# A change to a kernel

A Trainium2 kernel in raw Bass. Each change is traced through the code before it is run; then its result is given, and at the end why.

## The inputs

From the reference program:

~~~python
D_MODEL = 1024
BATCH = 1
SEQ = 512
DEPTH = 2
GRID_W = 64
N_MIXERS = 2
NA_HEADS = 16
NA_HEAD_DIM = D_MODEL // NA_HEADS
NA_KH = 8
NA_KW = 16
DA_HEADS = 8
DA_HEAD_DIM = D_MODEL // (2 * DA_HEADS)
Q_BLOCK = 128
T5_BUCKETS = 32
T5_MAX_DIST = 128
D_FF = 2816
CONV_WIDTH = 3
PLE_DIM = 256
N_NORMS = 5
N_A_LAYERS = (DEPTH + 1) // 2
N_B_LAYERS = DEPTH // 2
EPS = 1e-6
DEPTH_2 = 1
CHUNK = 64
HEAD_DIM = 64
N_MIX_HEADS = D_MODEL // HEAD_DIM
MLA_HEADS = N_MIX_HEADS // 4
RWKV_HEADS = (N_MIX_HEADS - MLA_HEADS) // 2
GDN_HEADS = N_MIX_HEADS - MLA_HEADS - RWKV_HEADS
RWKV_WIDTH = RWKV_HEADS * HEAD_DIM
MLA_WIDTH = MLA_HEADS * HEAD_DIM
GDN_WIDTH = GDN_HEADS * HEAD_DIM
MIX_WIDTH = RWKV_WIDTH + MLA_WIDTH + GDN_WIDTH
RWKV_DECAY_LORA = 64
RWKV_ICLR_LORA = 64
RWKV_GATE_LORA = 128
RWKV_GN_EPS = 64e-5
MLA_NOPE_DIM = 64
MLA_ROPE_DIM = 32
MLA_QK_DIM = MLA_NOPE_DIM + MLA_ROPE_DIM
MLA_V_DIM = HEAD_DIM
MLA_Q_LORA = 256
MLA_KV_LORA = 128
ROPE_BASE = 10000.0
def setup_inputs(seed=0):
    out = dict(first_inputs(seed))
    for name, value in second_inputs(seed + 1).items():
        if name != "x":
            out[name + "_2"] = value
    return out
def setup_inputs(seed=0):
    import zlib
    import numpy as np
    out = dict(_drawn_inputs(seed))
    spreads = {}
    factors = {'t5_table': 3.665,
     'ffn_conv_b': 3.503,
     'rwkv_w2_2': 8.0,
     'rwkv_a0_2': 8.0,
     'rwkv_k_k_2': 2.976,
     'rwkv_k_a_2': 2.774,
     'rwkv_gn_g_2': 8.0,
     'rwkv_gn_b_2': 53.357,
     'mla_q_norm_g_2': 8.0,
     'mla_w_uq_2': 2.777,
     'mla_kv_norm_g_2': 8.0,
     'mla_q_qk_g_2': 8.0,
     'mla_k_qk_g_2': 8.0,
     'gdn_o_norm_g_2': 7.171,
     'ln_ffn_g_2': 4.636,
     'rwkv_r_k_2': 2.807}
    for name, (base, spread) in spreads.items():
        noise = np.random.default_rng([zlib.crc32(name.encode()), seed]).standard_normal(out[name].shape)
        drawn = base * np.exp(spread * noise) if base else spread * noise
        out[name] = jnp.asarray(drawn.astype(out[name].dtype))
    for name, factor in factors.items():
        out[name] = (out[name] * factor).astype(out[name].dtype)
    return out
~~~

## The kernel

This version passes the check below. Parts that the changes do not touch are left out, as marked.

~~~python
import math
from collections import namedtuple
from contextlib import ExitStack
import numpy as np
import concourse.bass as bass
from concourse import mybir
F32 = mybir.dt.float32
F32R = mybir.dt.float32r
I32 = mybir.dt.int32
ALU = mybir.AluOpType
ACT = mybir.ActivationFunctionType
AX = mybir.AxisListType
LN_EXP = "natural_log_exp_and_others"
P = 128
S = 512
TT = S // P
D = 1024
DT = D // P
GRID_W, GRID_H = 64, 8
NA_HEADS, NA_KH, NA_KW = 16, 8, 16
QC = 16
NB = GRID_W // QC
# ... lines 23 to 29 left out
FT = FF // P
PLE_T = 2
FF2_T = 32
# ... lines 33 to 40 left out
BLK = 8
RING = 4
SLOTS = 4
FIRST = 3
# ... lines 45 to 48 left out
PARAMS = {}
# ... lines 50 to 57 left out
        PARAMS[name] = at
# ... lines 59 to 129 left out
class Program:
    def __init__(self, nc, ctx, dram):
        self.nc, self.dram = nc, dram
        self.sb = lambda name, shape, dt=F32: ctx.enter_context(nc.sbuf_tensor(name, shape, dt))
        with ExitStack() as under:
            self.qk_hi = under.enter_context(nc.sbuf_tensor("qk_hi", [P, 4, S], F32R))
        self.X = self.sb("X", [P, DT, S])
        self.H = self.sb("H", [P, DT, S])
        self.rstd = self.sb("rstd", [P, S])
        self.ring = self.sb("ring", [P, RING, BLK * P])
        self.par = self.sb("par", [P, N_PARAMS])
        self.const = self.sb("const", [P, N_CONSTS])
        self.ring_full = [ctx.enter_context(nc.semaphore(f"ring_full{i}")) for i in range(RING)]
        self.chunk_split = ctx.enter_context(nc.semaphore("chunk_split"))
# ... lines 144 to 146 left out
        self.chunk_done = ctx.enter_context(nc.semaphore("chunk_done"))
        self.g = 0
    def c(self, name, rows=slice(0, P)):
        at, n = CONSTS[name]
        return self.const[rows, at:at + n]
    def p(self, name, j=0, rows=slice(0, P)):
        return self.par[rows, PARAMS[name] + j:PARAMS[name] + j + 1]
    def refill(self, sp, n, after=0):
        w = self.dram["weights"]
        g0 = self.g + after
# ... lines 157 to 167 left out
class Stage:
    def __init__(self, prog, name):
        self.k, self.name, self.sems = prog, name, {}
    def __enter__(self):
        self.ctx = ExitStack()
# ... lines 173 to 181 left out
    def sem(self, name):
        self.sems[name] = self.k.nc.alloc_semaphore(f"{self.name}_{name}")
        return self.sems[name]
    def sb(self, name, shape, dt=F32):
        return self.ctx.enter_context(self.k.nc.sbuf_tensor(f"{self.name}_{name}", shape, dt))
# ... lines 187 to 195 stand in the diff
            self.w_hi = st.sb("w_hi", [P, slots, BLK * P], F32R)
            self.w_lo = st.sb("w_lo", [P, slots, BLK * P], F32R)
            self.r_hi = st.sb("r_hi", [P, rhs_slots or rhs_tiles, S], F32R)
# ... lines 199 to 205 stand in the diff
        return self.r_lo[:, n, :] if n < self.rhs_slots else self.more[n - self.rhs_slots][1]
    def round_chunk(self, act, turn, c):
        k, g = self.k, self.g0 + c
        act.wait_ge(k.ring_full[g % RING], turn * 16 + 16 * (g // RING + 1))
        if c >= self.slots:
            act.wait_ge(k.chunk_done, turn * RING + (g - self.slots + 1))
        act.activation(self.w_hi[:, c % self.slots, :], k.ring[:, g % RING, :], ACT.Copy).then_inc(self.w_rounded, 1)
    def split_chunk(self, dve, turn, c):
        k, g = self.k, self.g0 + c
        dve.wait_ge(self.w_rounded, turn * RING + (c + 1 - self.done_ahead))
        dve.tensor_tensor(self.w_lo[:, c % self.slots, :], k.ring[:, g % RING, :], self.w_hi[:, c % self.slots, :].bitcast(F32),
                          ALU.subtract).then_inc(k.chunk_split, 1)
    def round_rhs(self, act, src, slot):
        act.activation(self.hi(slot), src, ACT.Copy).then_inc(self.rhs_rounded, 1)
    def split_rhs(self, dve, src, slot, ready):
        dve.wait_ge(self.rhs_rounded, ready)
        dve.tensor_tensor(self.lo(slot), src, self.hi(slot).bitcast(F32),
                          ALU.subtract).then_inc(self.rhs_split, 1)
    def multiply(self, pe, psum, c, block, rhs_slot, start, stop):
        cols = slice(block * P, block * P + P)
        hi, lo = self.w_hi[:, c % self.slots, cols], self.w_lo[:, c % self.slots, cols]
        pe.matmul(psum, hi, self.hi(rhs_slot), start=start, stop=False)
        pe.matmul(psum, hi, self.lo(rhs_slot), start=False, stop=False)
        return pe.matmul(psum, lo, self.hi(rhs_slot), start=False, stop=stop)
def linker(eng, sem):
    count = [0]
    def link(ins):
        ins.then_inc(sem, 1)
        count[0] += 1
        eng.wait_ge(sem, count[0])
    return link
def load_weights(k, sp, g):
    sp.dma_start(k.ring[:, g, :], k.dram["weights"][g, :, :]).then_inc(k.ring_full[g], 16)
def load_start(k, sp):
    load_weights(k, sp, 0)
    for j in range(DT):
# ... lines 242 to 306 stand in the diff
        with eng.Fori(0, full // step) as turn:
# ... lines 308 to 333 stand in the diff
        if c >= ahead:
            split(0, c + SLOTS)
    with eng.Fori(0, n // RING - 2) as turn:
        for c in range(RING, 2 * RING):
            step(turn, c)
# ... lines 339 to 344 left out
def down_steps(eng, n, rhs, split, more=0, between=None):
    loops = n // RING - 2
# ... lines 347 to 355 left out
    for c in range((loops + 1) * RING, n):
        if c + 2 < n:
            rhs(0, c + 2)
        if c + SLOTS < n + more:
            split(0, c + SLOTS)
# ... lines 361 to 532 stand in the diff
    def evacuation(st, bank, tile_done, bank_free):
        gate, conv, gelu, value = (k.H[:, 2 * n:2 * n + 2, :] for n in range(4))
        step, gelu_done, mid_done = (st.sem(f"ffn{layer}_{n}") for n in ("step", "gelu_done", "mid_done"))
        def begin(dve):
            dve.sem_inc(mid_done, 2)
            dve.sem_inc(step, 1)
        def vector(dve, turn, j):
# ... lines 540 to 543 left out
            if j % 2:
                dve.tensor_tensor(value[:, b, :], bank(j), k.rstd[:, :], ALU.mult).then_inc(bank_free, 1)
# ... lines 546 to 567 left out
        def mid_ready(act, turn, c):
            act.wait_ge(mid_done, turn * 4 + (c + 3))
# ... lines 570 to 577 left out
def neighborhood(k, st, sp_, banks, sb, rhs, out):
    KEYS = GRID_H * KC
    PAIRS = NA_HEADS // 2
# ... lines 581 to 584 left out
    bias = sb("bias", [P, 4, NB, KEYS])
# ... lines 586 to 589 left out
    acc = banks[:, 0:3, :]
# ... lines 591 to 599 left out
    g0 = k.g
# ... lines 601 to 680 left out
        for _ in range(5):
# ... lines 682 to 707 left out
        last = PAIRS - 1
# ... lines 709 to 714 left out
        chunk((2, last), middle=lambda: scores(last, 1))
# ... lines 716 to 733 left out
        def split(c):
            sp_.split_chunk(dve, 0, c)
# ... lines 736 to 815 left out
        last = PAIRS - 1
# ... lines 817 to 882 left out
        last = PAIRS - 1
# ... lines 884 to 911 left out
    sq, ms = k.H[:, 4:6, :], k.H[:, 6:8, :]
# ... lines 913 to 916 left out
    acc = banks[:, 0:3, :]
# ... lines 918 to 921 left out
     halved, mixed, turned, t_free, weighed, o_out, squared, summed, ms_out, rs_done, normed, out_rounded, out_split, x_kept, qk_rounded, qk_split) = (st.sem(f"da_{n}") for n in (
         "x_squared", "gathered", "x_summed", "lned", "rstd_done", "evacuated", "lam_loaded", "prep", "lam_exped", "scored", "added",
         "maxed", "exped", "inverted", "halved", "mixed", "turned", "t_free", "weighed", "o_out", "squared", "summed", "ms_out",
         "rs_done", "normed", "out_rounded", "out_split", "x_kept", "qk_rounded", "qk_split"))
    rel_loaded = [st.sem(f"da_rel_loaded{n}") for n in range(2)]
    g0 = k.g + at
    def bank(c):
        return o_ps if c == FIRST else acc[:, c % 3, :]
# ... lines 930 to 933 left out
        first = blocks_before(n - 1) // DT if n else 0
# ... lines 935 to 1065 left out
        def split(c):
            sp_.split_chunk(dve, 0, at + c)
# ... lines 1068 to 1232 left out
    def round_x(act, j):
        act.activation(sp_.hi(rhs[j]), k.X[:, j, :], ACT.Copy, scale=k.p("g10", j)).then_inc(sp_.rhs_rounded, 1)
    def square_x(act, j):
        act.activation(k.H[:, j, :], k.X[:, j, :], ACT.Square).then_inc(x_squared, 1)
    def lo_x(dve, j):
        dve.wait_ge(sp_.rhs_rounded, rhs_at + j + 1)
        dve.scalar_tensor_tensor(out=sp_.lo(rhs[j]), in0=k.X[:, j, :], scalar=k.p("g10", j), in1=sp_.hi(rhs[j]).bitcast(F32),
                                 op0=ALU.mult, op1=ALU.subtract).then_inc(sp_.rhs_split, 1)
    def gather_x(dve, j):
        dve.wait_ge(x_squared, 2 * j + 2)
        dve.tensor_tensor(k.H[:, 2 * j, :], k.H[:, 2 * j, :], k.H[:, 2 * j + 1, :], ALU.add).then_inc(gathered, 1)
# ... lines 1244 to 1246 left out
AHEAD = 2
IN_SLOTS = 3
# ... lines 1249 to 1257 left out
    mid = sb("mid", [P, FT, S])
    proj_a = sb("proj_a", [P, 4, S])
    proj_b = mid[:, 4:8, :]
    pre, gate, prod = mid[:, 8:10, :], mid[:, 10:12, :], mid[:, 12:14, :]
# ... lines 1262 to 1265 left out
    g0 = k.g
    down_bank = [4, 5, 6, 7, 0, 1, 2, 3]
# ... lines 1268 to 1274 left out
    def out(o):
        return banks[:, down_bank[o], :]
    def chunk_done(eng, c):
        eng.wait_ge(k.chunk_done, g0 + c + 1)
    def up_done(eng, turn, j):
        eng.wait_ge(k.chunk_done, turn * 4 + (g0 + UP + j + 1))
    def out_done(eng, o):
        if o < DT - 1:
            eng.wait_ge(s["tile_done"], o + 1)
        else:
            chunk_done(eng, PB - 1)
# ... lines 1286 to 1292 left out
    ev = ffn_in_out(k, layer, mid)(st, up_bank, up_done, s["bank_free"])
    def sync(sp, pt_free=None, buffers_free=None):
        if pt_free:
            pt_free(sp)
        sp.dma_start(pt[:, :, :], k.dram["pT"][layer].rearrange("(t p) s -> p t s", p=P)).then_inc(s["pt_loaded"], 16)
        att.sync(sp, buffers_free) if buffers_free else att.sync(sp)
        k.refill(sp, GATE + DT - WO + (AHEAD + 1 if layer else 0), WO)
# ... lines 1300 to 1331 left out
        def up(turn, j, free=True, between=None):
# ... lines 1333 to 1340 left out
        def down(turn, c, start=False, stop=False):
# ... lines 1342 to 1348 left out
                    mm.then_inc(s["tile_done"], 1)
# ... lines 1350 to 1367 left out
        up(0, 3, free=False, between=lambda: mean_square(7, 1))
        up(0, 4, free=False)
        up(0, 5, free=False)
# ... lines 1371 to 1377 left out
        loops = (FT - 1) // RING - 1
# ... lines 1379 to 1523 left out
                    dve.tensor_tensor(k.X[:, j, :], k.X[:, j, :], m[:, j, :], ALU.add).then_inc(s["added"], 1)
# ... lines 1525 to 1529 left out
                dve.tensor_tensor(k.H[:, 0, :], k.H[:, 0, :], k.H[:, j, :], ALU.add).then_inc(s["gathered"], 1)
# ... lines 1531 to 1540 left out
        dve.sem_inc(s["bank_free"], 4)
# ... lines 1542 to 1596 left out
    def gpsimd(pool):
        ev.gpsimd(pool)
# ... lines 1599 to 1606 left out
        sp_ = Splitter(k, st, DT, DT + 2)
# ... lines 1608 to 1632 left out
            def _(sp):
                tail0.sync(sp)
                tail1.sync(sp, tail0.pt_free, tail0.buffers_free)
            @block.tensor
            def _(pe):
                tail0.tensor(pe)
                tail1.tensor(pe)
            @block.vector
            def _(dve):
                tail0.vector(dve)
                tail1.vector(dve)
            @block.scalar
            def _(act):
                tail0.scalar(act)
                tail1.scalar(act)
            @block.gpsimd
            def _(pool):
                tail0.gpsimd(pool)
                tail1.gpsimd(pool)
# ... lines 1652 to 1657 left out
class Ahead:
    def __init__(self, k, st, sp_, banks):
        self.k, self.sp_, self.banks = k, sp_, banks
        self.squared, self.gathered, self.summed, self.lned, self.rstd_done = (
            st.sem(f"ahead_{n}") for n in ("squared", "gathered", "summed", "lned", "rstd_done"))
        self.ctx = ExitStack()
    def place(self):
        k = self.k
        with ExitStack() as ctx:
            def sb(name, shape, dt=F32R):
                return ctx.enter_context(k.nc.sbuf_tensor(f"ahead_{name}", shape, dt))
            sb("under", [P, HYBRID_WORDS - LAYER_WORDS], F32)
            self.r_hi = sb("r_hi", [P, DT, S])
            self.w_hi, self.w_lo = (sb(name, [P, IN_SLOTS, BLK * P]) for name in ("w_hi", "w_lo"))
            self.r_lo = sb("r_lo", [P, DT, S])
# ... lines 1673 to 1675 left out
    def round_x(self, act, j):
        act.activation(self.r_hi[:, j, :], self.k.X[:, j, :], ACT.Copy, scale=self.k.p("ln_mix", j)).then_inc(self.sp_.rhs_rounded, 1)
    def square_x(self, act, j):
        act.activation(self.k.H[:, j, :], self.k.X[:, j, :], ACT.Square).then_inc(self.squared, 1)
    def lo_x(self, dve, j):
        dve.wait_ge(self.sp_.rhs_rounded, 2 * LAYER_RHS + j + 1)
        dve.scalar_tensor_tensor(out=self.r_lo[:, j, :], in0=self.k.X[:, j, :], scalar=self.k.p("ln_mix", j),
                                 in1=self.r_hi[:, j, :].bitcast(F32), op0=ALU.mult, op1=ALU.subtract).then_inc(self.sp_.rhs_split, 1)
    def gather_x(self, dve, j):
        dve.wait_ge(self.squared, j + 1)
        if j > 1:
            dve.wait_ge(self.gathered, j - 1)
        dve.tensor_tensor(self.k.H[:, 0, :], self.k.H[:, 0, :], self.k.H[:, j, :], ALU.add).then_inc(self.gathered, 1)
    def tensor(self, pe, pre_done):
        k, sp_ = self.k, self.sp_
# ... lines 1691 to 1702 left out
    def scalar(self, act, gate_added):
# ... lines 1704 to 1708 left out
        act.wait_ge(self.summed, 1)
        act.activation(k.rstd[:, :], self.banks[:, 6, :], ACT.Ln, scale=1.0 / D, bias=k.eps[:, 0:1]).then_inc(self.lned, 1)
        act.wait_ge(self.lned, 1)
        act.activation(k.rstd[:, :], k.rstd[:, :], ACT.Exp, scale=-0.5).then_inc(self.rstd_done, 1)
    def vector(self, dve):
        k, c = self.k, 2 * LAYER_CHUNKS + AHEAD
        dve.wait_ge(self.sp_.w_rounded, c + 1)
        dve.tensor_tensor(self.w_lo[:, AHEAD % IN_SLOTS, :], k.ring[:, c % RING, :], self.w_hi[:, AHEAD % IN_SLOTS, :].bitcast(F32),
                          ALU.subtract).then_inc(k.chunk_split, 1)
# ... lines 1718 to 1720 left out
def mixer_inputs(k, ahead, pi, kr, bi, ki, pc, rows2, cols):
    order = in2_order()
# ... lines 1723 to 1729 stand in the diff
        omm = st.sb("omm", [P, 11])
        omka = st.sb("omka", [P, MIX_T])
# ... lines 1732 to 1744 left out
        g0 = k.g
# ... lines 1746 to 1751 left out
        with k.nc.Block() as block:
            @block.sync
            def _(sp):
                k.refill(sp, IN_T - AHEAD - 1, AHEAD + 1)
            @block.tensor
            def _(pe):
# ... lines 1758 to 1927 left out
                        dve.sem_inc(s["bank_free"], 1)
                    else:
                        dve.tensor_tensor(pi[:, order[c], :], acc[:, c % 4, :], k.rstd[:, :], ALU.mult).then_inc(s["bank_free"], 1)
# ... lines 1931 to 2019 left out
def chunk_operators(k, pi, bi, kr, ki, mt, n0, pc, el, rows, cols):
# ... lines 2021 to 2023 left out
    PAIRS = 2 * MIX_T
# ... lines 2025 to 2038 left out
        ps = st.ps("ps", [P, 8, S])
# ... lines 2040 to 2050 left out
        def bank(i, n):
            if i == 0 and n < 6:
                n = (n + 4) % 6
            return SETUP[((0, 9, 20, 31, 42, 51)[i] + n) % 3]
# ... lines 2055 to 2609 left out
        self.ms = ms
# ... lines 2611 to 2616 left out
    def c(self, name, rows=slice(0, P)):
        at, n = MLA_CONSTS[name]
        return self.mc[rows, at:at + n]
def recurrence(k, mt, n0, qt, y0, pi, la):
# ... lines 2621 to 2623 left out
    with Stage(k, "rec") as st:
# ... lines 2625 to 2627 left out
        ready, stepped, y_done, added = (st.sem(n) for n in ("ready", "stepped", "y_done", "added"))
        loaded, weights_loaded, squared, scaled, silued, gq_done, trig, chain, sin_done, summed = (st.sem(n) for n in (
            "loaded", "weights_loaded", "squared", "scaled", "silued", "gq_done", "trig", "chain", "sin_done", "summed"))
        with k.nc.Block() as block:
# ... lines 2632 to 2693 left out
            def _(dve):
# ... lines 2695 to 2717 left out
                dve.tensor_scalar(la.gq, k.par[:, at:at + 2], MLA_QK ** -0.5, None, ALU.mult).then_inc(gq_done, 1)
# ... lines 2719 to 2725 left out
                dve.wait_ge(added, 2 * NCH)
# ... lines 2727 to 2729 left out
C3 = TWO_PI - C1 - C2
ROUND = 1.5 * 2 ** 23
# ... lines 2732 to 2738 stand in the diff
        ms = la.ms
        vt = st.sb("vt", [P, TT, 256])
        t2 = st.sb("t2", [P, 2, S])
        nmax, tot, inv = (st.sb(n, [P, 2, 2]) for n in ("nmax", "tot", "inv"))
        names = ("mean_done", "squared", "var_done", "ln_done", "rs_done", "o_mid", "o_done", "out_done", "a_ps", "a_out", "qk_sq", "v_ps", "v_out",
                 "cos_done", "sin_times", "roped", "normed", "scored", "masked", "maxed", "exped", "inverted", "w_done", "turned", "et_out",
                 "weighed", "tile_a", "tile_b", "added", "lat_ln", "lat_rs")
        s = {n: st.sem(n) for n in names}
# ... lines 2747 to 2755 left out
        misc = pi[r32, MISC, :]
        s_ps, t_ps, o_ps = a[:, 0:2, :], a[:, 2:4, :], ms[:, 1:3, :]
# ... lines 2758 to 2763 stand in the diff
            return a[:, 1 + w % 3, :]
# ... lines 2765 to 2771 stand in the diff
                    pe.wait_ge(s["squared"], w + 1)
                    if w >= 3:
                        pe.wait_ge(s["ln_done"], w - 2)
                    pe.matmul(sc(w), k.c("heads"), sq[order[w]], start=True, stop=True).then_inc(s["var_done"], 1)
                def up(u):
# ... lines 2777 to 2839 left out
                        mm.then_inc(s["tile_b"], 1)
# ... lines 2841 to 2918 left out
                out_b(5, 3)
                for m in range(7):
# ... lines 2921 to 2926 stand in the diff
                    act.wait_ge(s["var_done"], w + 1)
                    if w < 6:
                        n = order[w]
                        eps = 1 if n < MIX_T else 0
                        act.activation(sq[n], sc(w), ACT.Ln, scale=1.0 / 64, bias=k.eps[:, eps:eps + 1]).then_inc(s["ln_done"], 1)
# ... lines 2932 to 2937 left out
                    act.activation(nrs[at], sc(w), ACT.Ln, scale=1.0 / MLA_QK, bias=k.eps[:, 0:1]).then_inc(s["ln_done"], 1)
# ... lines 2939 to 2942 left out
                def head_square(n):
                    src = (q + key[0:2] + [misc])[n]
                    dst = nsq[n] if n < 5 else nsq[5][r32, :]
# ... lines 2946 to 3028 left out
                for n in range(2 * TT):
# ... lines 3030 to 3032 left out
                    if n in (1, 2, 3):
                        sp_.round_chunk(act, 0, n + 2)
                    elif n in (5, 6):
# ... lines 3036 to 3043 stand in the diff
                def evacuate(u):
                    dve.wait_ge(s["a_ps"], u + 1)
                    dst = (q + key)[u - 3]
                    dve.tensor_tensor(dst, va(u), la.rs_q if u < 6 else la.rs_kv, ALU.mult).then_inc(s["a_out"], 1)
# ... lines 3048 to 3059 left out
                    dve.tensor_tensor(sq[n], y[n], gate, ALU.mult).then_inc(s["out_done"], 1)
# ... lines 3061 to 3092 left out
                    dve.tensor_tensor(k.X[:, m, :], k.X[:, m, :], acc[m % 2], ALU.add).then_inc(s["added"], 1)
# ... lines 3094 to 3136 left out
                for n in range(2 * TT):
# ... lines 3138 to 3143 left out
                    if n in (1, 2, 3):
                        sp_.split_chunk(dve, 0, n + 2)
                    elif n in (5, 6):
                        sp_.split_chunk(dve, 0, n + 1)
# ... lines 3148 to 3182 stand in the diff
        pi = sb("pi", [P, IN_T, S])
        bi = sb("bi", [P, MIX_T, S])
        kr = sb("kr", [P, MIX_T, TT, 2, P])
# ... lines 3186 to 3188 left out
        with ExitStack() as ctx2:
            def sb2(name, shape):
                return ctx2.enter_context(k.nc.sbuf_tensor(name, shape, F32))
# ... lines 3192 to 3194 left out
            mixer_inputs(k, ahead, pi, kr, bi, ki, pc, rows2, cols)
            ahead.ctx.close()
            mt, n0 = sb2("mt", [P, 2 * MIX_T, NCH, CHUNK]), sb2("n0", [P, 2 * MIX_T, NCH, CHUNK])
            rows = [pi[:, R_WA, :], pi[:, R_G, :], rows2]
# ... lines 3199 to 3208 stand in the diff
        k.eps = k.sb("eps", [P, 4])
        with Stage(k, "eps") as st:
            with nc.Block() as block:
                @block.vector
                def _(dve):
                    for j, v in enumerate((EPS, GN_EPS, -math.pi / 2, 0.0)):
                        dve.memset(k.eps[:, j:j + 1], v)
        with ExitStack() as both:
            banks = both.enter_context(nc.psum_tensor("l_banks", [P, 8, S], F32))
            ahead = layers(k, banks)
# ... lines 3219 to 3279 left out
    first = np.clip(query - NA_KW // 2, 0, GRID_W - NA_KW)
# ... lines 3281 to 3307 left out
    dram = {n: nc.dram_tensor(n, a.shape, mybir.dt.from_np(a.dtype), kind="ExternalInput").ap()
            for n, a in arrays.items()}
    dram["outT"] = nc.dram_tensor("outT", (D, S), F32, kind="ExternalOutput").ap()
# ... lines 3311 to 3313 left out
~~~

## The check

Each version is built for the chip and then run in the instruction-level simulator with its race detector on. The run must end, and the outputs must be finite and agree with the reference within bounds. A version can fail by a data race, a semaphore race, a deadlock, NaN or inf, wrong values, a read of memory that it has not written, or a refusal by the build. The simulator fills memory that was never written with NaN and refuses most reads of bytes that still belong to an earlier tile.

## Change 1, to the kernel above

~~~diff
--- before.py
+++ after.py
@@ -187,9 +187,9 @@
     def ps(self, name, shape):
         return self.ctx.enter_context(self.k.nc.psum_tensor(f"{self.name}_{name}", shape, F32))
 class Splitter:
-    def __init__(self, k, st, rhs_tiles, rhs_slots=None, slots=SLOTS, ahead=None):
+    def __init__(self, k, st, rhs_tiles, rhs_slots=None, slots=SLOTS, ahead=None, done_ahead=0, prefix=""):
         self.k, self.g0, self.rhs_slots, self.slots = k, k.g, rhs_slots or rhs_tiles, slots
-        self.done_ahead = AHEAD + 1 if ahead else 0
+        self.done_ahead = done_ahead
         if ahead:
             self.w_hi, self.w_lo, self.r_hi, self.r_lo = ahead.w_hi, ahead.w_lo, ahead.r_hi, ahead.r_lo
         else:
@@ -199,7 +199,7 @@
             self.r_lo = st.sb("r_lo", [P, rhs_slots or rhs_tiles, S], F32R)
         self.more = []
         self.w_rounded, self.rhs_rounded, self.rhs_split = (
-            st.sem(n) for n in ("w_rounded", "rhs_rounded", "rhs_split"))
+            st.sem(prefix + n) for n in ("w_rounded", "rhs_rounded", "rhs_split"))
     def hi(self, n):
         return self.r_hi[:, n, :] if n < self.rhs_slots else self.more[n - self.rhs_slots][0]
     def lo(self, n):
@@ -242,65 +242,6 @@
         sp.dma_start(k.X[:, j, :], k.dram["xT"][j * P:j * P + P, :]).then_inc(k.x_loaded[j], 16)
     for g in range(1, RING):
         load_weights(k, sp, g)
-def keep_busy(pe, k, bank, n):
-    for _ in range(n):
-        pe.matmul(bank, k.c("ones"), k.const[:, 0:S], start=True, stop=True)
-class Front:
-    def __init__(self, k, st, splitter, rhs=None, pre=None, ms=None):
-        self.k, self.s, self.rhs, self.pre = k, splitter, rhs, pre
-        if pre:
-            self.ms = ms if ms is not None else st.ps("ms", [P, 2, S])
-            self.squared, self.gathered, self.summed, self.lned, self.rstd_done = (
-                st.sem(n) for n in ("squared", "gathered", "summed", "lned", "rstd_done"))
-    def scalar(self, act):
-        k, s = self.k, self.s
-        s.round_chunk(act, 0, 0)
-        for j in range(DT):
-            if self.pre:
-                act.activation(s.r_hi[:, j, :], k.X[:, j, :], ACT.Copy, scale=k.p(self.pre, j)).then_inc(s.rhs_rounded, 1)
-            else:
-                s.round_rhs(act, self.rhs[:, j, :], j)
-        for c in range(1, s.slots):
-            s.round_chunk(act, 0, c)
-        if self.pre:
-            for j in range(DT):
-                act.activation(k.H[:, j, :], k.X[:, j, :], ACT.Square).then_inc(self.squared, 1)
-    def scalar_rstd(self, act):
-        k = self.k
-        if self.pre:
-            act.preload_act_table_set(LN_EXP)
-            act.wait_ge(self.summed, 1)
-            act.activation(k.rstd[:, :], self.ms[:, 1, :], ACT.Ln, scale=1.0 / D, bias=k.eps[:, 0:1]).then_inc(self.lned, 1)
-            act.wait_ge(self.lned, 1)
-            act.activation(k.rstd[:, :], k.rstd[:, :], ACT.Exp, scale=-0.5).then_inc(self.rstd_done, 1)
-    def vector(self, dve):
-        k, s = self.k, self.s
-        s.split_chunk(dve, 0, 0)
-        for j in range(DT):
-            if self.pre:
-                dve.wait_ge(s.rhs_rounded, j + 1)
-                dve.scalar_tensor_tensor(out=s.r_lo[:, j, :], in0=k.X[:, j, :], scalar=k.p(self.pre, j),
-                                         in1=s.r_hi[:, j, :].bitcast(F32), op0=ALU.mult,
-                                         op1=ALU.subtract).then_inc(s.rhs_split, 1)
-            else:
-                s.split_rhs(dve, self.rhs[:, j, :], j, j + 1)
-        s.split_chunk(dve, 0, 1)
-        s.split_chunk(dve, 0, 2)
-        if self.pre:
-            for j in range(1, DT):
-                dve.wait_ge(self.squared, j + 1)
-                if j > 1:
-                    dve.wait_ge(self.gathered, j - 1)
-                dve.tensor_tensor(k.H[:, 0, :], k.H[:, 0, :], k.H[:, j, :], ALU.add).then_inc(self.gathered, 1)
-        if s.slots > 3:
-            s.split_chunk(dve, 0, 3)
-    def vector_rstd(self, dve):
-        if self.pre:
-            dve.wait_ge(self.rstd_done, 1)
-    def tensor_after(self, pe):
-        if self.pre:
-            pe.wait_ge(self.gathered, DT - 1)
-            pe.matmul(self.ms[:, 1, :], self.k.c("ones"), self.k.H[:, 0, :], start=True, stop=True).then_inc(self.summed, 1)
 def turns(eng, n, step=4):
     full = n // step * step
     if full:
@@ -308,26 +249,6 @@
             yield turn * step, step
     if n > full:
         yield full, n - full
-def slots_ahead(eng, n, split, step=None, first=None):
-    loops = max((n - SLOTS) // RING - 1, 0)
-    if first:
-        first(eng)
-    for c in range(min(RING, n)):
-        if step:
-            step(0, c)
-        if c + SLOTS < n:
-            split(0, c + SLOTS)
-    if loops:
-        with eng.Fori(0, loops) as turn:
-            for c in range(RING, 2 * RING):
-                if step:
-                    step(turn, c)
-                split(turn, c + SLOTS)
-    for c in range((loops + 1) * RING, n):
-        if step:
-            step(0, c)
-        if c + SLOTS < n:
-            split(0, c + SLOTS)
 def up_steps(eng, n, split, step, rhs, ahead=0):
     for c in range(RING):
         step(0, c)
@@ -361,172 +282,6 @@
 class Evacuation:
     def __init__(self, vector=None, scalar=None, gpsimd=None, begin=None, mid_ready=None):
         self.vector, self.scalar, self.gpsimd, self.begin, self.mid_ready = vector, scalar, gpsimd, begin, mid_ready
-def project(k, name, n_tiles, rhs, evacuation, pre=None):
-    with Stage(k, name) as st:
-        sp_ = Splitter(k, st, DT)
-        front = Front(k, st, sp_, rhs, pre)
-        acc = st.ps("acc", [P, 4, S])
-        bank_free = st.sem("bank_free")
-        g0 = k.g
-        def tile_done(eng, turn, j):
-            eng.wait_ge(k.chunk_done, turn * 4 + (g0 + j + 1))
-        ev = evacuation(st, lambda j: acc[:, j % 4, :], tile_done, bank_free)
-        with k.nc.Block() as block:
-            @block.sync
-            def _(sp):
-                k.refill(sp, n_tiles)
-            @block.tensor
-            def _(pe):
-                def tile(turn, j, first=False, between=None):
-                    pe.wait_ge(bank_free, turn * 4 + (j + 1))
-                    pe.wait_ge(k.chunk_split, turn * 4 + (g0 + j + 1))
-                    for b in range(DT):
-                        if first:
-                            pe.wait_ge(sp_.rhs_split, b + 1)
-                        mm = sp_.multiply(pe, acc[:, j % 4, :], j, b, b, b == 0, b == DT - 1)
-                        if between and b == DT // 2:
-                            between(pe)
-                    mm.then_inc(k.chunk_done, 1)
-                if g0:
-                    keep_busy(pe, k, acc[:, 3, :], 4)
-                for j in range(4):
-                    tile(0, j, first=j == 0)
-                    if j == 1:
-                        front.tensor_after(pe)
-                with pe.Fori(0, n_tiles // 4 - 1) as turn:
-                    for j in range(4):
-                        tile(turn, j + 4)
-                for j in range(n_tiles // 4 * 4, n_tiles):
-                    tile(0, j)
-            @block.vector
-            def _(dve):
-                if ev.begin:
-                    ev.begin(dve)
-                dve.sem_inc(bank_free, 4)
-                front.vector(dve)
-                slots_ahead(dve, n_tiles, lambda turn, c: sp_.split_chunk(dve, turn, c),
-                          ev.vector and (lambda turn, j: ev.vector(dve, turn, j)), front.vector_rstd)
-            @block.scalar
-            def _(act):
-                if not pre:
-                    act.preload_act_table_set(LN_EXP)
-                front.scalar(act)
-                slots_ahead(act, n_tiles, lambda turn, c: sp_.round_chunk(act, turn, c),
-                          ev.scalar and (lambda turn, j: ev.scalar(act, turn, j)), front.scalar_rstd)
-            if ev.gpsimd:
-                @block.gpsimd
-                def _(pool):
-                    ev.gpsimd(pool)
-        k.g += n_tiles
-def up_down(k, name, n_up, n_down, evacuation, mid, pre):
-    with Stage(k, name) as st:
-        sp_ = Splitter(k, st, DT, DT + 2)
-        banks = st.ps("banks", [P, 8, S])
-        front = Front(k, st, sp_, None, pre, banks[:, 6:8, :])
-        bank_free, tile_done, added, stored = (st.sem(n) for n in ("bank_free", "tile_done", "added", "stored"))
-        g0, g1 = k.g, k.g + n_up
-        down_bank = [4, 5, 6, 7, 0, 1, 2, 3]
-        def bank(j):
-            return banks[:, j % 4, :]
-        def out(o):
-            return banks[:, down_bank[o], :]
-        def up_done(eng, turn, j):
-            eng.wait_ge(k.chunk_done, turn * 4 + (g0 + j + 1))
-        def out_done(eng, o):
-            if o < DT - 1:
-                eng.wait_ge(tile_done, o + 1)
-            else:
-                eng.wait_ge(k.chunk_done, g1 + n_down)
-        ev = evacuation(st, bank, up_done, bank_free)
-        with k.nc.Block() as block:
-            @block.sync
-            def _(sp):
-                k.refill(sp, n_up + n_down)
-                for o in range(DT):
-                    sp.wait_ge(added, o + 1)
-                    sp.dma_start(k.dram["outT"][o * P:o * P + P, :], k.X[:, o, :]).then_inc(stored, 16)
-                sp.wait_ge(stored, 16 * DT)
-            @block.tensor
-            def _(pe):
-                def up(turn, j, first=False):
-                    pe.wait_ge(bank_free, turn * 4 + (j + 1))
-                    pe.wait_ge(k.chunk_split, turn * 4 + (g0 + j + 1))
-                    for b in range(DT):
-                        if first:
-                            pe.wait_ge(sp_.rhs_split, b + 1)
-                        mm = sp_.multiply(pe, bank(j), j, b, b, b == 0, b == DT - 1)
-                    mm.then_inc(k.chunk_done, 1)
-                def down(turn, c, start=False, stop=False):
-                    pe.wait_ge(sp_.rhs_split, turn * RING + (DT + c + 1))
-                    pe.wait_ge(k.chunk_split, turn * RING + (g1 + c + 1))
-                    for o in range(DT):
-                        if start and o >= 4:
-                            pe.wait_ge(bank_free, n_up + o - 3)
-                        mm = sp_.multiply(pe, out(o), n_up + c, o, DT + c % 2, start, stop)
-                        if stop and o < DT - 1:
-                            mm.then_inc(tile_done, 1)
-                    mm.then_inc(k.chunk_done, 1)
-                keep_busy(pe, k, banks[:, 3, :], 4)
-                for j in range(8):
-                    up(0, j, first=j == 0)
-                    if j == 1:
-                        front.tensor_after(pe)
-                with pe.Fori(0, n_up // 4 - 2) as turn:
-                    for j in range(8, 12):
-                        up(turn, j)
-                for c in range(RING):
-                    down(0, c, start=c == 0)
-                loops = (n_down - 1) // RING - 1
-                with pe.Fori(0, loops) as turn:
-                    for c in range(RING, 2 * RING):
-                        down(turn, c)
-                for c in range((loops + 1) * RING, n_down):
-                    down(0, c, stop=c == n_down - 1)
-            @block.vector
-            def _(dve):
-                if ev.begin:
-                    ev.begin(dve)
-                dve.sem_inc(bank_free, 4)
-                front.vector(dve)
-                front.vector_rstd(dve)
-                def rhs(turn, c):
-                    sp_.split_rhs(dve, mid[:, turn * RING + c, :], DT + c % 2, turn * RING + (DT + c + 1))
-                up_steps(dve, n_up, lambda turn, c: sp_.split_chunk(dve, turn, c), lambda turn, j: ev.vector(dve, turn, j),
-                         rhs)
-                down_steps(dve, n_down, rhs, lambda turn, c: sp_.split_chunk(dve, turn, n_up + c))
-                for o in range(DT):
-                    out_done(dve, o)
-                    dve.tensor_tensor(k.X[:, o, :], k.X[:, o, :], out(o), ALU.add).then_inc(added, 1)
-            @block.scalar
-            def _(act):
-                front.scalar(act)
-                front.scalar_rstd(act)
-                def rhs(turn, c):
-                    if c >= 2:
-                        act.wait_ge(k.chunk_done, turn * RING + (g1 + c - 1))
-                    ev.mid_ready(act, turn, c)
-                    sp_.round_rhs(act, mid[:, turn * RING + c, :], DT + c % 2)
-                up_steps(act, n_up, lambda turn, c: sp_.round_chunk(act, turn, c), lambda turn, j: ev.scalar(act, turn, j),
-                         rhs)
-                down_steps(act, n_down, rhs, lambda turn, c: sp_.round_chunk(act, turn, n_up + c))
-        k.g += n_up + n_down
-def scaled_out(k, dst, scales=None):
-    def evacuation(st, bank, tile_done, bank_free):
-        def vector(dve, turn, j):
-            tile_done(dve, turn, j)
-            scale = 1.0 if scales is None else k.par[:, bass.ds(turn * 4 + (j + PARAMS[scales]), 1)]
-            dve.scalar_tensor_tensor(out=dst[:, turn * 4 + j, :], in0=bank(j), scalar=scale,
-                                     in1=k.rstd[:, :], op0=ALU.mult, op1=ALU.mult).then_inc(bank_free, 1)
-        return Evacuation(vector)
-    return evacuation
-def added_out(k):
-    def evacuation(st, bank, tile_done, bank_free):
-        def vector(dve, turn, j):
-            tile_done(dve, turn, j)
-            dve.tensor_tensor(k.X[:, turn * 4 + j, :], k.X[:, turn * 4 + j, :], bank(j),
-                              ALU.add).then_inc(bank_free, 1)
-        return Evacuation(vector)
-    return evacuation
 def ffn_in_out(k, layer, mid):
     cw = [PARAMS[f"cw{layer}{j}"] for j in range(3)]
     cb = PARAMS[f"cb{layer}"]
@@ -1723,7 +1478,7 @@
     shifted = [c for c in range(IN_T) if order[c] not in (MISC, G_GATE, G_GATE + 1, G_GATE + 2, M_Q, M_Q + 1, M_KV)]
     with Stage(k, "in2") as st:
         st.sb("ahead", [P, AHEAD_WORDS])
-        sp_ = Splitter(k, st, DT, slots=IN_SLOTS, ahead=ahead)
+        sp_ = Splitter(k, st, DT, slots=IN_SLOTS, ahead=ahead, done_ahead=AHEAD + 1)
         acc, side = ahead.banks[:, 0:4, :], ahead.banks[:, 4:8, :]
         bank_a, bank_b, bank_c, bank_d = (side[:, n, :] for n in range(4))
         raw1 = st.sb("raw1", [P, S])
@@ -2732,7 +2487,141 @@
 PI_BELOW = float(np.nextafter(np.float32(math.pi), np.float32(0)))
 OUT_SLOTS = 3
 OUT_A = [5, 6, 7, 0, 1, 2]
-def mixer_tail(k, pi, y, la):
+def relu_squared(k, mid):
+    def evacuation(st, bank, tile_done, bank_free):
+        relu = k.H[:, 0:4, :]
+        relu_free = st.sem("relu_free")
+        def begin(dve):
+            dve.sem_inc(relu_free, 4)
+        def vector(dve, turn, j):
+            tile_done(dve, turn, j)
+            dve.wait_ge(relu_free, turn * 4 + (j + 1))
+            dve.scalar_tensor_tensor(out=relu[:, j % 4, :], in0=bank(j), scalar=0.0, in1=k.rstd[:, :],
+                                     op0=ALU.max, op1=ALU.mult).then_inc(bank_free, 1)
+        def scalar(act, turn, j):
+            act.wait_ge(bank_free, turn * 4 + (j + 5))
+            act.activation(mid[:, turn * 4 + j, :], relu[:, j % 4, :], ACT.Square).then_inc(relu_free, 1)
+        def mid_ready(act, turn, c):
+            act.wait_ge(relu_free, turn * 4 + (c + 5))
+        return Evacuation(vector, scalar, begin=begin, mid_ready=mid_ready)
+    return evacuation
+class Network:
+    def __init__(self, k):
+        self.k = k
+        with ExitStack() as ctx:
+            def sb(name, shape, dt=F32R):
+                return ctx.enter_context(k.nc.sbuf_tensor(f"net_{name}", shape, dt))
+            self.r_hi = sb("r_hi", [P, DT + 2, S])
+            self.w_hi = sb("w_hi", [P, SLOTS, BLK * P])
+            self.r_lo = sb("r_lo", [P, DT + 2, S])
+            sb("pad_r", [P, 2 * S])
+            self.w_lo = sb("w_lo", [P, SLOTS, BLK * P])
+            sb("pad_w", [P, S])
+            self.mid = sb("mid", [P, FF2_T, S], F32)
+    def begin(self, st, added, free):
+        k = self.k
+        self.added, self.free = added, free
+        self.g0, self.g1 = k.g, k.g + FF2_T
+        self.sp_ = Splitter(k, st, DT, DT + 2, ahead=self, prefix="net_")
+        names = ("squared", "gathered", "summed", "lned", "rstd_done", "bank_free", "tile_done", "out_added", "stored")
+        self.s = {n: st.sem(f"net_{n}") for n in names}
+        self.ev = relu_squared(k, self.mid)(st, self.bank, self.up_done, self.s["bank_free"])
+    def bank(self, j):
+        return self.free[j % 4]
+    def out(self, o):
+        return self.free[(4 + o) % DT]
+    def up_done(self, eng, turn, j):
+        eng.wait_ge(self.k.chunk_done, turn * 4 + (self.g0 + j + 1))
+    def round_x(self, act, j):
+        act.wait_ge(self.added, DT + j + 1)
+        act.activation(self.r_hi[:, j, :], self.k.X[:, j, :], ACT.Copy, scale=self.k.p("ln_ffn", j)).then_inc(self.sp_.rhs_rounded, 1)
+    def square_x(self, act, j):
+        act.activation(self.k.H[:, j, :], self.k.X[:, j, :], ACT.Square).then_inc(self.s["squared"], 1)
+    def lo_x(self, dve, j):
+        dve.wait_ge(self.sp_.rhs_rounded, j + 1)
+        dve.scalar_tensor_tensor(out=self.r_lo[:, j, :], in0=self.k.X[:, j, :], scalar=self.k.p("ln_ffn", j),
+                                 in1=self.r_hi[:, j, :].bitcast(F32), op0=ALU.mult, op1=ALU.subtract).then_inc(self.sp_.rhs_split, 1)
+    def gather_x(self, dve, j):
+        dve.wait_ge(self.s["squared"], j + 1)
+        if j > 1:
+            dve.wait_ge(self.s["gathered"], j - 1)
+        dve.tensor_tensor(self.k.H[:, 0, :], self.k.H[:, 0, :], self.k.H[:, j, :], ALU.add).then_inc(self.s["gathered"], 1)
+    def sync(self, sp):
+        for o in range(DT):
+            sp.wait_ge(self.s["out_added"], o + 1)
+            sp.dma_start(self.k.dram["outT"][o * P:o * P + P, :], self.k.X[:, o, :]).then_inc(self.s["stored"], 16)
+        sp.wait_ge(self.s["stored"], 16 * DT)
+    def tensor(self, pe):
+        k, sp_ = self.k, self.sp_
+        def up(turn, j):
+            if j >= 4:
+                pe.wait_ge(self.s["bank_free"], turn * 4 + (j - 3))
+            pe.wait_ge(k.chunk_split, turn * 4 + (self.g0 + j + 1))
+            for b in range(DT):
+                mm = sp_.multiply(pe, self.bank(j), j, b, b, b == 0, b == DT - 1)
+            mm.then_inc(k.chunk_done, 1)
+        def down(turn, c, start=False, stop=False):
+            pe.wait_ge(sp_.rhs_split, turn * RING + (DT + c + 1))
+            pe.wait_ge(k.chunk_split, turn * RING + (self.g1 + c + 1))
+            for o in range(DT):
+                if start and o >= 4:
+                    pe.wait_ge(self.s["bank_free"], FF2_T + o - 7)
+                mm = sp_.multiply(pe, self.out(o), FF2_T + c, o, DT + c % 2, start, stop)
+                if stop and o < DT - 1:
+                    mm.then_inc(self.s["tile_done"], 1)
+            mm.then_inc(k.chunk_done, 1)
+        for b in range(DT):
+            pe.wait_ge(sp_.rhs_split, b + 1)
+            for j in range(FIRST):
+                if b == 0:
+                    pe.wait_ge(k.chunk_split, self.g0 + j + 1)
+                mm = sp_.multiply(pe, self.bank(j), j, b, b, b == 0, b == DT - 1)
+                if b == DT - 1:
+                    mm.then_inc(k.chunk_done, 1)
+        pe.wait_ge(self.s["gathered"], DT - 1)
+        pe.matmul(self.free[7], k.c("ones"), k.H[:, 0, :], start=True, stop=True).then_inc(self.s["summed"], 1)
+        for j in range(FIRST, 8):
+            up(0, j)
+        with pe.Fori(0, FF2_T // 4 - 2) as turn:
+            for j in range(8, 12):
+                up(turn, j)
+        for c in range(RING):
+            down(0, c, start=c == 0)
+        loops = (FF2_T - 1) // RING - 1
+        with pe.Fori(0, loops) as turn:
+            for c in range(RING, 2 * RING):
+                down(turn, c)
+        for c in range((loops + 1) * RING, FF2_T):
+            down(0, c, stop=c == FF2_T - 1)
+    def vector(self, dve):
+        k, sp_ = self.k, self.sp_
+        self.ev.begin(dve)
+        dve.wait_ge(self.s["rstd_done"], 1)
+        def rhs(turn, c):
+            sp_.split_rhs(dve, self.mid[:, turn * RING + c, :], DT + c % 2, turn * RING + (DT + c + 1))
+        up_steps(dve, FF2_T, lambda turn, c: sp_.split_chunk(dve, turn, c), lambda turn, j: self.ev.vector(dve, turn, j), rhs)
+        down_steps(dve, FF2_T, rhs, lambda turn, c: sp_.split_chunk(dve, turn, FF2_T + c))
+        for o in range(DT):
+            if o < DT - 1:
+                dve.wait_ge(self.s["tile_done"], o + 1)
+            else:
+                dve.wait_ge(k.chunk_done, self.g1 + FF2_T)
+            dve.tensor_tensor(k.X[:, o, :], k.X[:, o, :], self.out(o), ALU.add).then_inc(self.s["out_added"], 1)
+    def scalar(self, act):
+        k, sp_ = self.k, self.sp_
+        act.preload_act_table_set(LN_EXP)
+        act.wait_ge(self.s["summed"], 1)
+        act.activation(k.rstd[:, :], self.free[7], ACT.Ln, scale=1.0 / D, bias=k.eps[:, 0:1]).then_inc(self.s["lned"], 1)
+        act.wait_ge(self.s["lned"], 1)
+        act.activation(k.rstd[:, :], k.rstd[:, :], ACT.Exp, scale=-0.5).then_inc(self.s["rstd_done"], 1)
+        def rhs(turn, c):
+            if c >= 2:
+                act.wait_ge(k.chunk_done, turn * RING + (self.g1 + c - 1))
+            self.ev.mid_ready(act, turn, c)
+            sp_.round_rhs(act, self.mid[:, turn * RING + c, :], DT + c % 2)
+        up_steps(act, FF2_T, lambda turn, c: sp_.round_chunk(act, turn, c), lambda turn, j: self.ev.scalar(act, turn, j), rhs)
+        down_steps(act, FF2_T, rhs, lambda turn, c: sp_.round_chunk(act, turn, FF2_T + c))
+def mixer_end(k, pi, y, la, net):
     with Stage(k, "mt") as st:
         sp_ = Splitter(k, st, DT, slots=OUT_SLOTS)
         a = st.ps("a", [P, 5, S])
@@ -2758,6 +2647,8 @@
         acc = [a[:, 4, :], ms[:, 0, :]]
         last = [a[:, 4, :], ms[:, 0, :], a[:, 0, :], a[:, 1, :], a[:, 2, :], a[:, 3, :], ms[:, 1, :], ms[:, 2, :]]
         g0 = k.g
+        k.g += DT
+        net.begin(st, s["added"], last)
         def va(u):
             return (a[:, 4, :], a[:, 0, :], ms[:, 0, :])[u % 3]
         def sc(w):
@@ -2765,7 +2656,8 @@
         with k.nc.Block() as block:
             @block.sync
             def _(sp):
-                k.refill(sp, DT)
+                k.refill(sp, DT + 2 * FF2_T, -DT)
+                net.sync(sp)
             @block.tensor
             def _(pe):
                 def var(w):
@@ -2921,6 +2813,7 @@
                     out_b(m, 4)
                 out_b(7, 3)
                 out_b(7, 4)
+                net.tensor(pe)
             @block.scalar
             def _(act):
                 def ln(w):
@@ -3036,8 +2929,16 @@
                         sp_.round_chunk(act, 0, n + 1)
                     if n == TT + 1:
                         heads_out(0)
+                net.sp_.round_chunk(act, 0, 0)
                 empty(2 * TT - 1)
+                net.sp_.round_chunk(act, 0, 1)
                 heads_out(1)
+                net.sp_.round_chunk(act, 0, 2)
+                for m in range(DT):
+                    net.round_x(act, m)
+                    net.square_x(act, m)
+                net.sp_.round_chunk(act, 0, 3)
+                net.scalar(act)
             @block.vector
             def _(dve):
                 link = linker(dve, s["inverted"])
@@ -3148,35 +3049,28 @@
                     if n == TT + 1:
                         dve.wait_ge(sp_.rhs_rounded, 7)
                         dve.tensor_tensor(sp_.r_lo[:, 3, :], o_ps[:, 0, :], sp_.r_hi[:, 3, :].bitcast(F32), ALU.subtract).then_inc(sp_.rhs_split, 1)
+                net.sp_.split_chunk(dve, 0, 0)
+                net.sp_.split_chunk(dve, 0, 1)
                 dve.wait_ge(sp_.rhs_rounded, 8)
                 dve.tensor_tensor(sp_.r_lo[:, 4, :], o_ps[:, 1, :], sp_.r_hi[:, 4, :].bitcast(F32), ALU.subtract).then_inc(sp_.rhs_split, 1)
-                for m in range(DT):
-                    if m == DT - 1:
-                        dve.wait_ge(k.chunk_done, g0 + DT)
-                    else:
-                        dve.wait_ge(s["tile_b"], m + 1)
-                    dve.tensor_tensor(k.X[:, m, :], k.X[:, m, :], last[m], ALU.add).then_inc(s["added"], 1)
-                dve.wait_ge(s["added"], 2 * DT)
-        k.g += DT
-def relu_squared(k, mid):
-    def evacuation(st, bank, tile_done, bank_free):
-        relu = k.H[:, 0:4, :]
-        relu_free = st.sem("relu_free")
-        def begin(dve):
-            dve.sem_inc(relu_free, 4)
-        def vector(dve, turn, j):
-            tile_done(dve, turn, j)
-            dve.wait_ge(relu_free, turn * 4 + (j + 1))
-            dve.scalar_tensor_tensor(out=relu[:, j % 4, :], in0=bank(j), scalar=0.0, in1=k.rstd[:, :],
-                                     op0=ALU.max, op1=ALU.mult).then_inc(bank_free, 1)
-        def scalar(act, turn, j):
-            act.wait_ge(bank_free, turn * 4 + (j + 5))
-            act.activation(mid[:, turn * 4 + j, :], relu[:, j % 4, :], ACT.Square).then_inc(relu_free, 1)
-        def mid_ready(act, turn, c):
-            act.wait_ge(relu_free, turn * 4 + (c + 5))
-        return Evacuation(vector, scalar, begin=begin, mid_ready=mid_ready)
-    return evacuation
+                net.sp_.split_chunk(dve, 0, 2)
+                for m in range(DT + 1):
+                    if m < DT:
+                        if m == DT - 1:
+                            dve.wait_ge(k.chunk_done, g0 + DT)
+                        else:
+                            dve.wait_ge(s["tile_b"], m + 1)
+                        dve.tensor_tensor(k.X[:, m, :], k.X[:, m, :], last[m], ALU.add).then_inc(s["added"], 1)
+                    if m:
+                        net.lo_x(dve, m - 1)
+                    if m > 2:
+                        net.gather_x(dve, m - 2)
+                net.gather_x(dve, DT - 1)
+                net.sp_.split_chunk(dve, 0, 3)
+                net.vector(dve)
+        k.g += 2 * FF2_T
 def hybrid(k, ahead):
+    net = Network(k)
     with ExitStack() as ctx:
         def sb(name, shape):
             return ctx.enter_context(k.nc.sbuf_tensor(name, shape, F32))
@@ -3199,10 +3093,7 @@
             chunk_operators(k, pi, bi, kr, ki, mt, n0, pc, el, rows, cols)
             la = Latent(pi, bi, ki, kr, ctx.enter_context(k.nc.psum_tensor("la_ms", [P, 3, S], F32)))
             recurrence(k, mt, n0, [bi[:, i, :] for i in range(MIX_T)] + [gk[:, i, :] for i in range(MIX_T)], (v, gv), pi, la)
-        mixer_tail(k, pi, y, la)
-    with ExitStack() as ctx:
-        mid = ctx.enter_context(k.nc.sbuf_tensor("mid", [P, FF2_T, S], F32))
-        up_down(k, "ff", FF2_T, FF2_T, relu_squared(k, mid), mid, "ln_ffn")
+        mixer_end(k, pi, y, la, net)
 def build(nc, dram):
     with ExitStack() as ctx:
         k = Program(nc, ctx, dram)
~~~

### Trace

1. The diff in its order.
   - `Splitter`: takes `done_ahead` and `prefix`; semaphore names get the prefix.
   - `keep_busy`, `Front`, `slots_ahead`, `project`, `up_down`, `scaled_out`, `added_out`: removed.
   - `mixer_inputs`: passes `done_ahead=AHEAD + 1`.
   - `relu_squared`: moved up; new `Network` with buffers `net_r_hi`, `net_w_hi`, `net_r_lo`, two pads, `net_w_lo`, `net_mid`, and semaphores under `net_`.
   - `mixer_end`: does `k.g += DT` early, calls `net.begin(st, s["added"], last)`, refills `DT + 2 * FF2_T` with offset `-DT`.
   - PE, ACT and DVE run the network in the mixer's block; the final DVE loop mixes adds with `lo_x` and `gather_x`.
   - `hybrid`: builds `Network(k)` first; the `ff` stage goes.

2. Splitter counts. `mixer_inputs` formerly got `AHEAD + 1` = 3 because `ahead` was given, and now gets 3 explicitly. The network's splitter passes `ahead=self` with `done_ahead` 0, so split c waits for `net_w_rounded` >= c + 1. ACT rounds chunks 0, 1, 2, then 3, each incrementing a fresh semaphore. Split 3 waits for 4. These agree.

3. Chunk numbering. With G the entry value, the mixer's splitter and `g0` take G before `k.g += DT`. The network gets g0 = G + 8 and g1 = G + 40. `refill(..., -DT)` starts at (G + 8) - 8 = G, for 72 chunks. The end adds 64 to G + 8, giving G + 72. Does the mixer tail still use its own base? The printed DVE wait is `g0 + DT`, with the local G. The numbering closes.

4. Space. The network takes 20 + 16 + 20 + 4 + 16 + 2 + 64 = 142 KiB. X, H, rstd and ring take 16 + 16 + 2 + 16 = 50 KiB. That leaves about 16 KiB of the 208 for params, constants and eps. The exact counts are left out, but the old `ff` stage held 64 KiB of `mid` plus the 72 KiB splitter, so growth is the 6 KiB of pads. No refusal shows here.

5. Overlay. `Network.__init__` closes its stack, so these addresses are also those of `pi` (27 tiles by the width constants, 54 KiB), `bi`, `kr` and the later buffers. `net_w_hi` covers bytes 20 to 36 KiB, which are `pi` tiles 10 to 17. The first write is `net.sp_.round_chunk(act, 0, 0)` before `empty(2 * TT - 1)`. Which of these tiles is live then depends on lines left out. `net_r_hi` is written only after `added` >= 9, and `mid` only after PE has finished up chunks, hence after its mixer work.

6. PSUM hand-over. `last` is `[a4, ms0, a0, a1, a2, a3, ms1, ms2]`, so `net.bank(0)` = a4, `bank(1)` = ms0, `bank(2)` = a0, `bank(3)` = a1. In the removed version a whole Block end stood between the DVE adds reading these banks and the first up matmul. Now PE runs `net.tensor(pe)` right after `out_b(7, 4)`. Which wait holds each first write until the matching add has read its bank?

7. The DVE loop by hand. m = 0: add 0 reads a4. m = 1: add 1 reads ms0, then `lo_x(0)` raises `net_rhs_split` to 1. m = 2: add 2 reads a0, then `lo_x(1)` raises it to 2. m = 3: add 3 reads a1, then `lo_x(2)` and `gather_x(1)`. m = 8: `lo_x(7)` and `gather_x(6)`. Then come `gather_x(7)` and split 3.

8. The PE loop by hand. b = 0: `pe.wait_ge(sp_.rhs_split, 1)`, then for j = 0, 1, 2 a wait for `chunk_split` >= g0 + j + 1 and three matmuls into `bank(j)`, the first with `start=True`.
   - Bank 0 (a4): `lo_x(0)` waits for `rhs_rounded` >= 1; ACT's `round_x(0)` waited for `added` >= 9, which is add 0 complete. Ordered.
   - Bank 1 (ms0): add 1 is before `lo_x(0)` in the DVE queue.
   - Bank 2 (a0): add 2 comes after `lo_x(0)`, so `rhs_split` >= 1 says nothing about it.

9. Can another wait cover bank 2? `chunk_split` >= g0 + 3 is raised by `net.sp_.split_chunk(dve, 0, 2)`, which stands before the add loop. The semaphore `added` is awaited by ACT: `round_x(0)` needs only 9, while add 2 makes it 11. PE has no `added` wait in `net.tensor`, and `bank_free` is waited only for j >= 4. DVE's `s["tile_b"]` >= 3 orders the mixer's PE write before add 2, the other direction. The mixer's last PE work, `out_b(7, 4)`, precedes the handshake and need not follow add 2. PE may therefore write a0 while add 2 reads it, or before.

10. Is it the same bank and quadrants? Add 2 reads `last[2]` = `a[:, 0, :]`, all 128 partitions, 512 fp32. The matmul writes `free[2]`, the same view in full. The Trainium skill's PSUM page says two engines on one bank and quadrant at once raise a collision. Six matmuls before the write may give add 2 time, but that is timing, not a semaphore. The suspicion stands.

11. Remaining places. `up(0, 3)` writes a1 after split 3, which follows all adds. The sum matmul into `free[7]` waits for `gathered` >= 7, past add 7. Down banks 4 to 7 come later still. For down o = 4..7 the `bank_free` waits are 29 to 32, covering up tiles 28 to 31. `up_steps` raises `bank_free` by one per tile, and the j - 3 wait fits a start from 0. `relu_free` starts at 4 through `begin`, placed after the gathers, with the ACT side behind `summed`. No count is short.

12. Weighing. The overlay of `net_w_hi` on `pi` cannot be settled from printed lines. The printed fault is a0: PE's b = 0, j = 2 write against DVE's add 2, with no semaphore path between them. It needs no loop trip and precedes the network's values. If the race detector judges by ordering it should report this; if the simulated timing happens to be kind, values would stay right. The forecast is a data race on that bank.

Verdict before the run: it fails with a data race (chance of passing: 17 in 100).

### Result

The version failed with a data race.

~~~text
PsumBankConflict: PSUM bank conflict (core 0): PE WRITE(mt_a) and the earlier DVE READ(mt_a) both use PSUM bank 3, partitions 0-31, and nothing orders them: the earlier instruction is DVE instruction #1587 and engine PE is only synchronized with DVE instructions through #1586.
Prior Instruction I-16111 : DVE TensorTensor wait:S[mt_tile_b]>=3 out=[dt.float32@X_set+1024:[[4096, 128], [1, 512]]] in=[dt.float32@X_set+1024:[[4096, 128], [1, 512]], dt.float32@mt_a_set:[[2560, 128], [1, 512]]] op=AluOpType.add  update:S[mt_added]++1
Current Instruction I-14766 :  PE Matmult wait:S[chunk_split]>=254 out=[dt.float32@mt_a_set:[[2560, 128], [1, 512]]] in=[dt.float32r@net_r_hi_set:[[5120, 128], [1, 512]], dt.float32r@net_w_hi_set+2048:[[4096, 128], [1, 128]]] start_tensor_calc=True stop_tensor_calc=False tile_size=(128, 128) tile_position=(0, 0) 
~~~

## Trying a fix

Steps 8 to 10 found this. DVE instruction #1587 is add 2, waiting for `mt_tile_b` >= 3; #1586 is `lo_x(0)`, the last DVE instruction PE knows. PE's `j = 2` matmul at `chunk_split` >= 254 writes the same `mt_a` bank. A wait for `added` must supply the missing edge.

~~~diff
--- before.py
+++ after.py
@@ -2575,4 +2575,5 @@
             for j in range(FIRST):
                 if b == 0:
+                    pe.wait_ge(self.added, DT + j + 1)
                     pe.wait_ge(k.chunk_split, self.g0 + j + 1)
                 mm = sp_.multiply(pe, self.bank(j), j, b, b, b == 0, b == DT - 1)
~~~

For `j` = 0, 1, 2 PE now waits for `added` >= 9, 10, 11, so adds 0, 1 and 2 have read their banks first. The adds wait only for mixer work that PE has already issued, so no cycle arises. Later increments come from DVE in queue order. Bank 3 remains covered by split 3. The remaining risk is the overlay of `net_r_hi`, `net_r_lo` or `net_mid` on mixer buffers, whose placement is partly left out. Chance of passing: 82 in 100.

The patched version deadlocked.

~~~text
DeadlockException: Deadlock detected!
simulate(): machine quiescent with 42 timeline(s) still parked — deadlock:
  core 0 I-14871: parked on DeviceAcquire { device: Engine { engine: PE, component: WAIT_STAGE }, role: OTHER, parts: DeviceParts { mask: 65535, mode: 0 } }
  core 0 I-14871: parked on SemWait { wait: SyncWait { sync_type: semaphore, id: 104, ant_name: Some("chunk_split"), wait_mode: sem_ge_imm, wait_value: Some(256), wait_reg: None }, receive_overhead_ns: 29 }
  core 0 I-14872: parked on DeviceAcquire { device: Engine { engine: PE, component: WAIT_STAGE }, role: OTHER, parts: DeviceParts { mask: 65535, mode: 0 } }
  core 0 I-14873: parked on DeviceAcquire { device: Engine { engine: PE, component: WAIT_STAGE }, role: OTHER, parts: DeviceParts { mask: 65535, mode: 0 } }
[cut]
~~~

### A second try, on top of the first

The first fault is gone; another that it hid now shows. The message is cut, but I-14871 on PE waits for `chunk_split` >= 256. The earlier value 254 was tile 2, so 256 is `up(0, 4)`. Split 4 on DVE needs `net_w_rounded` >= 5, hence ACT's round 4, which likely follows `ev.scalar(act, 0, 0)` in `up_steps`. That call waits for `bank_free` >= 5. The removed `project` and `up_down` began `bank_free` at 4; `Network` has no such increment, so after tile 0 it stands at 1. Step 11 missed this reader. PE's `j - 3` and `FF2_T + o - 7` already fit a start from 0, so only `scalar` in `relu_squared` is 4 too high. Its base must become `j + 1`. The `relu_free` counts rightly keep their start of 4.

~~~diff
--- before.py
+++ after.py
@@ -2500,5 +2500,5 @@
                                      op0=ALU.max, op1=ALU.mult).then_inc(bank_free, 1)
         def scalar(act, turn, j):
-            act.wait_ge(bank_free, turn * 4 + (j + 5))
+            act.wait_ge(bank_free, turn * 4 + (j + 1))
             act.activation(mid[:, turn * 4 + j, :], relu[:, j % 4, :], ACT.Square).then_inc(relu_free, 1)
         def mid_ready(act, turn, c):
~~~

Tile j's DVE evacuation makes `bank_free` j + 1, so ACT squares exactly the tile just written, then rounds the next chunk. DVE reuses a `relu` slot at `relu_free` >= j + 1, after the square of tile j - 4; `mid_ready` at c + 5 also matches. PE's waits are untouched. The rest of the network has not yet run, so a race from `net_mid` over mixer buffers remains possible, but no other printed count is off. Chance of passing: 84 in 100.

The patched version passed the check.

The run confirms both waits, though not on a chip. Together they cure the faults: at `j` = 0 and 1 the `added` wait repeats order already there, and `j` = 2 gives up only an unsafe overlap. The first try says that a wait for `added` must supply the edge; that is one choice, since `rhs_split` >= 2, which `lo_x(1)` raises after add 2, would give `j` = 2 the same order. In the first try's text "Bank 3" is `self.bank(3)`, a1, not the message's PSUM bank 3. The second cause's "likely" is not needed: the printed lines of `up_steps` put `split(0, 4)` after `step(0, 0)`. The check reports no other fault.

## Why change 1 failed

Two rules decide the case. From the Trainium skill's PSUM page: two engines may not use one bank and quadrant at once, so a semaphore must order them. And a wait's threshold has to be reachable: when the starting value of a semaphore drops by 4, each wait on it has to drop by 4 or be shown to fit.

Before the change, the adds and the up matmuls stood in separate Blocks, and `dve.sem_inc(bank_free, 4)` stood in the removed `up_down`, while `relu_squared` moved unchanged.

A chip could be harmed by the first fault: the skill page reports wrong reads on collision, and an early `start=True` write would destroy the sum that add 2 needs. Whether timing hits it is not run. The second fault depends on no timing: the wait for a count that nobody can raise would hang there too.

The trace in hindsight. The forecast was right. Steps 8 to 10 decided it, and they hold.

Step 11 is false in "No count is short": the start from 0 fits PE's `j - 3` but not ACT's `j + 5`. DVE gets no further than split 4 after its tile 0, so the count stays at 1.

Step 12 is false in "if the simulated timing happens to be kind, values would stay right": the first try's run shows the hang that would follow.

Step 5's 27 tiles rests on left-out lines. Its overlay doubt is settled for the simulator, since the patched version keeps that layout.

To carry over. When a stage with its own Block is folded into the previous one, find for each PSUM bank's first new write the wait that covers its last old read. When a semaphore's initial increment is dropped, recount every engine's waits on it, helpers moved unchanged included.
